# A change to a kernel

A Trainium2 kernel in raw Bass. Each change is traced through the code before it is run; then its result is given, and at the end why.

## The inputs

From the reference program:

~~~python
D_MODEL = 2048
BATCH = 1
SEQ = 256
DEPTH = 1
N_HEADS = 16
HEAD_DIM = 128
D_ATTN = N_HEADS * HEAD_DIM
MOBA_BLOCK = 256
MOBA_TOPK = 3
Q_CHUNK = 16
ROPE_THETA = 500000.0
ROT_DIM = HEAD_DIM // 4
D_RNN = 2048
N_RNN_BLOCKS = 16
RNN_BLOCK = D_RNN // N_RNN_BLOCKS
CONV_WIDTH = 4
LRU_C = 8.0
MEM_LEN = 256
MEM_HEADS = 4
MEM_HEAD_DIM = 128
D_MEM = MEM_HEADS * MEM_HEAD_DIM
D_FF = -(-8 * D_MODEL // (3 * 256)) * 256
IN_WIDTH = 2 * D_RNN + 3 * D_ATTN + 2 * D_MODEL
RMS_EPS = 1e-6
NEG_INF = -1e30
kernel_name = "hawk_moba_gated_hybrid"
_drawn_inputs = setup_inputs
def setup_inputs(seed: int = 0) -> dict:
    key = jax.random.key(seed)
    ks = jax.random.split(key, 32)
    f32 = jnp.float32
    def nrm(k, shape, fan_in):
        return jax.random.normal(k, shape, f32) * (fan_in ** -0.5)
    def gain(k, shape):
        return 1.0 + 0.02 * jax.random.normal(k, shape, f32)
    def bias(k, shape):
        return 0.01 * jax.random.normal(k, shape, f32)
    L = DEPTH
    x = jax.random.normal(ks[0], (BATCH, SEQ, D_MODEL), f32)
    mem = jax.random.normal(ks[1], (BATCH, MEM_LEN, D_MODEL), f32)
    offset = jax.random.randint(ks[2], (BATCH, 1), 0, 1024, dtype=jnp.int32)
    positions = (offset + jnp.arange(SEQ, dtype=jnp.int32)[None, :]).astype(jnp.int32)
    a_init = jax.random.uniform(ks[3], (L, D_RNN), f32, 0.9, 0.999)
    lru_lambda = jnp.log(a_init) - jnp.log1p(-a_init)
    return {
        "x": x,
        "mem": mem,
        "positions": positions,
        "norm_mix_g": gain(ks[4], (L, D_MODEL)),
        "w_in": nrm(ks[5], (L, D_MODEL, IN_WIDTH), D_MODEL),
        "conv_w": nrm(ks[6], (L, CONV_WIDTH, D_RNN), CONV_WIDTH),
        "conv_b": bias(ks[7], (L, D_RNN)),
        "lru_w_a": nrm(ks[8], (L, N_RNN_BLOCKS, RNN_BLOCK, RNN_BLOCK), RNN_BLOCK),
        "lru_b_a": bias(ks[9], (L, D_RNN)),
        "lru_w_i": nrm(ks[10], (L, N_RNN_BLOCKS, RNN_BLOCK, RNN_BLOCK), RNN_BLOCK),
        "lru_b_i": bias(ks[11], (L, D_RNN)),
        "lru_lambda": lru_lambda,
        "w_rnn_proj": nrm(ks[12], (L, D_RNN, D_MODEL), D_RNN),
        "w_attn_proj": nrm(ks[13], (L, D_ATTN, D_MODEL), D_ATTN),
        "w_mix_out": nrm(ks[14], (L, D_MODEL, D_MODEL), D_MODEL),
        "norm_xq_g": gain(ks[15], (L, D_MODEL)),
        "norm_mem_g": gain(ks[16], (L, D_MODEL)),
        "w_xq": nrm(ks[17], (L, D_MODEL, D_MEM), D_MODEL),
        "w_xkv": nrm(ks[18], (L, D_MODEL, 2 * D_MEM), D_MODEL),
        "w_xo": nrm(ks[19], (L, D_MEM, D_MODEL), D_MEM),
        "norm_ffn_g": gain(ks[20], (L, D_MODEL)),
        "w_ffn_gate": nrm(ks[21], (L, D_MODEL, D_FF), D_MODEL),
        "w_ffn_up": nrm(ks[22], (L, D_MODEL, D_FF), D_MODEL),
        "w_ffn_down": nrm(ks[23], (L, D_FF, D_MODEL), D_FF),
        "norm_final_g": gain(ks[24], (D_MODEL,)),
    }
def setup_inputs(seed=0):
    import zlib
    import numpy as np
    out = dict(_drawn_inputs(seed))
    spreads = {}
    factors = {'norm_mix_g': 7.397,
     'conv_b': 7.219,
     'lru_b_a': 8.0,
     'lru_b_i': 8.0,
     'norm_xq_g': 8.0,
     'norm_mem_g': 8.0,
     'norm_ffn_g': 16.387,
     'norm_final_g': 8.076}
    for name, (base, spread) in spreads.items():
        noise = np.random.default_rng([zlib.crc32(name.encode()), seed]).standard_normal(out[name].shape)
        drawn = base * np.exp(spread * noise) if base else spread * noise
        out[name] = __import__('jax').numpy.asarray(drawn.astype(out[name].dtype))
    for name, factor in factors.items():
        out[name] = (out[name] * factor).astype(out[name].dtype)
    return out
~~~

## The kernel

This version passes the check below. Parts that the changes do not touch are left out, as marked.

~~~python
import numpy as np
import concourse.bass as bass
from concourse import mybir
from contextlib import ExitStack
F32 = mybir.dt.float32
F32R = mybir.dt.float32r
I32 = mybir.dt.int32
ALU = mybir.AluOpType
ACT = mybir.ActivationFunctionType
AX = mybir.AxisListType.X
P = 128
SEQ, D, F, MEM = 256, 2048, 5632, 256
TT = SEQ // P
GW = 512
KG = D // GW
NB = GW // P
KT = D // P
R = 4
LEAD = R
CK = 2
CG = KT // CK
WARM_UP = 7
EPS = 1e-6
ATT_SCALE = float(P) ** -0.5
FA, FB = 6, 5
ROT = 16
IN_COLS = {"xr": 0, "yr": D, "q": 2 * D, "k": 3 * D, "v": 4 * D, "g_rnn": 5 * D, "g_attn": 6 * D}
GELU_C = 0.7978845608028654
TWO_PI = 6.283185307179586
MAGIC = 12582912.0
PI_PARTS = [6.25, 0.03125, 0.0019340515136718750]
PI_PARTS.append(TWO_PI - sum(PI_PARTS))
STAGES = ["rnn_in", "rnn_out", "attn_in", "attn_out", "mix", "cross", "cross_out", "up_a", "down_a", "up_b", "down_b"]
_CH = [3 * KG * CG, KG * CG, 4 * KG * CG, KG * CG, KG * CG, 3 * CG, KG * 2, 2 * FA * CG, KG * FA * 2, 2 * FB * CG, KG * FB * 2]
_GR = [3 * KG, KG, 4 * KG, KG, KG, 3, KG, 2 * FA, KG, 2 * FB, KG]
CH0 = {s: sum(_CH[:i]) for i, s in enumerate(STAGES)}
GR0 = {s: sum(_GR[:i]) for i, s in enumerate(STAGES)}
CHUNKS = sum(_CH)
X_SIGNALS = [0, 1, 2, 4, 6]
OUT_PARTS = [slice(0, GW), slice(GW, D - GW), slice(D - GW, D)]
CW, CB, BA, BI, LAM = 0, 4, 5, 6, 7
def build(nc, dram):
    ctx = ExitStack()
    with ctx:
        sems = {}
        def sem(name):
            if name not in sems:
                sems[name] = ctx.enter_context(nc.semaphore(name))
            return sems[name]
        K1 = 1024
        total = 207 * K1
        ctx.enter_context(nc.sbuf_tensor("arena", [P, total], mybir.dt.uint8))
        arena = nc.sbuf_base - total
        top = [0]
        def region(size):
            top[0] += size
            assert top[0] <= total
            return arena + top[0] - size
        def at(name, offset, shape, dt=F32):
            return nc.alloc_sbuf_tensor_at(name, [P] + shape, dt, offset=offset)
        def new(name, shape, dt=F32):
            size = 4 * int(np.prod(shape))
            return at(name, region((size + 31) // 32 * 32), shape, dt)
# ... lines 64 to 68 left out
        U, V, G, S = region(32 * K1), region(32 * K1), region(16 * K1), region(16 * K1)
# ... lines 70 to 76 left out
        rgate = at("r_gate", U + 8 * K1, [NB, SEQ])
        igate = at("i_gate", U + 12 * K1, [NB, SEQ])
        decay = at("lru_decay", U + 16 * K1, [NB, SEQ])
# ... lines 80 to 83 left out
        qtok = at("q_tok", U + 4 * K1, [TT, GW])
        vtok = at("v_tok", U + 8 * K1, [TT, GW])
        kT = at("k_T", U + 12 * K1, [NB, SEQ])
        qT = at("q_T", U + 16 * K1, [NB, SEQ])
        prob = at("prob", U + 20 * K1, [NB, 3 * P])
        probT = at("prob_T", U + 26 * K1, [NB, 3 * P])
        cprob = at("cross_prob", U + 20 * K1, [TT, NB, MEM])
        gated = at("gated_rnn", G, [TT, D])
        xres = at("x_res", G, [TT, D])
        sig_attn = at("sig_attn", S, [TT, D])
        cprobT = at("cross_prob_T", S, [MEM // P, NB, SEQ])
        chi = at("cross_hi", S + 8 * K1, [NB, SEQ], F32R)
        clo = at("cross_lo", S + 12 * K1, [NB, SEQ], F32R)
        gate_tok = at("gate_tok", S, [TT, GW])
        silu = at("silu_tok", S + 4 * K1, [TT, GW])
        arena_of = [region(4 * K1), region(4 * K1)]
        stage = [at(f"stage{n}", arena_of[n], [TT, GW]) for n in range(2)]
        sq_sum, sq_next = at("square_sums_T", arena_of[0], [NB, SEQ]), at("squares_T", arena_of[1], [NB, SEQ])
        LW = region(8 * K1)
        lw = [at("lru_w0", LW, [2, NB, P]), at("lru_w1", LW + 4 * K1, [2, NB, P])]
        gain_final = at("gain_final", LW, [D])
        PAD = region(4 * NB * (4 + SEQ))
        xTp = at("conv_in_T", PAD, [NB, 4 + SEQ])
        junk = at("junk", PAD, [TT, GW])
        consts = new("consts", [P + 2 * P + ROT])
        ident, mask, inv_freq = consts[:, 0:P], consts[:, P:3 * P], consts[:, 3 * P:3 * P + ROT]
        xT_in = at("x_T_in", U + 16 * K1, [KT, SEQ])
        sq_late = [at(f"x_squares_T{n}", U + (8 + 4 * n) * K1, [NB, SEQ]) for n in range(2)]
        x_gained = at("x_gained_T", U, [NB, SEQ])
        memT_in = at("mem_T_in", S, [KT, MEM])
        table = new("params", [12, KT])
        params, gains = table[:, 0:8], table[:, 8:12]
        neg_ba, half_bi, neg_sp8 = new("neg_b_a", [KT]), new("half_b_i", [KT]), new("neg_8_softplus", [KT])
        pj = [new("block_params0", [8, NB]), new("block_params1", [8, NB])]
        pos_i, pos_f = new("pos_i", [TT], I32), new("pos_f", [TT])
        rope = new("rope_tmp", [5, TT, ROT])
        cos, sin = new("cos", [TT, NB, ROT]), new("sin", [TT, NB, ROT])
        rt = new("rope_products", [4, TT, NB, ROT])
        sp = new("softplus_tmp", [4, KT])
        pw, ones, warm = new("minus_half", [TT]), new("ones", [1]), new("unused", [1])
        ss = {n: new("ss_" + n, [TT, KG]) for n in ("x1", "x2", "x3")}
        ss.update({n: new("ss_" + n, [TT]) for n in ("x", "mem")})
        var = {n: new("var_" + n, [TT]) for n in ss}
        rstd = {n: new("rstd_" + n, [TT]) for n in ss}
        hrstd = {n: new("hrstd_" + n, [TT]) for n in ss}
        smax, nmax = new("smax", [TT, NB]), new("nmax", [TT, NB])
        psum_, rsum = new("prob_sum", [TT, NB]), new("prob_rsum", [TT, NB])
        gps = [ctx.enter_context(nc.psum_tensor(f"group{p}", [P, TT, GW], F32)) for p in range(2)]
        side = [ctx.enter_context(nc.psum_tensor(f"side{p}", [P, NB, SEQ], F32)) for p in range(2)]
# ... lines 133 to 137 left out
        START = 1
        def slot_of(n, i=0, per=0):
            return n % R, n // R + i * (per // R)
        def buf_of(g, i=0, per=0):
            return g % 2, g // 2 + i * (per // 2)
        def wait_product(engine, end, i=0, per=0):
            s, used = slot_of(end - 1, i, per)
            engine.wait_ge(w_used[s], START + used + 1)
        def wait_taken(engine, g, i=0, per=0):
            p, before = buf_of(g, i, per)
            engine.wait_ge(taken[p], START + before + 1)
        block = ctx.enter_context(nc.Block())
        @block.sync
        def _(sync):
            def load(n, i, per, w, row, col):
                s, before = slot_of(n, i, per)
                sync.wait_ge(w_ready[s], START + before)
                sync.dma_start(raw[:, s], w[row:row + CK * P, bass.ds(col, GW)].rearrange("(k p) n -> p k n", p=P))\
                    .then_inc(raw_full[s], 16)
            def group(n, i, per, w, col, rows_=KT, row0=0):
                for c in range(rows_ // CK):
                    load(n + c, i, per, w, row0 + c * CK * P, col)
            w_in = dram["w_in"]
            with sync.Fori(0, KG // 2) as i:
                for h in range(2):
                    n = CH0["rnn_in"] + h * 3 * CG
                    j = 2 * i + h
                    for m, name in enumerate(("xr", "yr", "g_rnn")):
                        group(n + m * CG, i, 6 * CG, w_in, IN_COLS[name] + j * GW)
                        if name == "xr":
                            sync.wait_ge(sem(f"lru_z{h}"), START + i)
                            for a, gate in enumerate(("lru_w_a", "lru_w_i")):
                                sync.dma_start(lw[h][:, a], dram[gate][bass.ds(j * NB, NB), :, :].rearrange("n k m -> k n m"))\
# ... lines 171 to 200 left out
        def _(pool):
            G_ = nc.gpsimd
            G_.memset(ones[:, :], 1.0)
            G_.memset(pw[:, :], -0.5).then_inc(sem("pw_set"), 1)
            pool.wait_ge(sem("pw_set"), 1)
            chain = [0]
            def then(inst):
                chain[0] += 1
                inst.then_inc(sem("pool_chain"), 1)
                pool.wait_ge(sem("pool_chain"), chain[0])
            def root_of(name):
                pool.wait_ge(sem("var_" + name), 1)
                G_.tensor_tensor(rstd[name][:, :], var[name][:, :], pw[:, :], ALU.pow).then_inc(sem("rstd_" + name), 1)
            def square(x, j):
                then(G_.tensor_tensor((sq_sum if j == 0 else sq_next)[:, :, :], x, x, ALU.mult))
                if j > 0:
                    then(G_.tensor_tensor(sq_sum[:, :, :], sq_sum[:, :, :], sq_next[:, :, :], ALU.add))
            def add_tiles():
                for half in (NB // 2, NB // 4):
                    then(G_.tensor_tensor(sq_sum[:, 0:half, :], sq_sum[:, 0:half, :], sq_sum[:, half:2 * half, :], ALU.add))
            def rstd_of_mean(name):
                pool.wait_ge(sem(name + "_mean"), 1)
                then(G_.tensor_scalar(var[name][:, :], ss[name][:, :], EPS, None, ALU.add))
                then(G_.tensor_tensor(rstd[name][:, :], var[name][:, :], pw[:, :], ALU.pow))
                G_.tensor_scalar(hrstd[name][:, :], rstd[name][:, :], 0.5, None, ALU.mult).then_inc(sem("rstd_" + name), 1)
            pool.wait_ge(sem("series_arg"), 1)
            w, w2, acc = sp[:, 0, :], sp[:, 3, :], neg_sp8[:, :]
            then(G_.tensor_scalar(acc, w2, 1.0 / 15, 1.0 / 13, ALU.mult, ALU.add))
            for k in (11, 9, 7, 5, 3, 1):
                then(G_.tensor_tensor(acc, acc, w2, ALU.mult))
                then(G_.tensor_scalar(acc, acc, 1.0 / k, None, ALU.add))
            then(G_.tensor_tensor(acc, acc, w, ALU.mult))
            then(G_.tensor_scalar(acc, acc, -16.0, None, ALU.mult))
            then(G_.tensor_tensor(acc, acc, sp[:, 2, :], ALU.add))
            pool.dma_start(consts[:, :], dram["consts"]).then_inc(sem("consts_loaded"), 16)
            def square_of(j, squares):
                pool.wait_ge(sem(f"xT_loaded{j}"), 16)
                return G_.tensor_tensor(squares[:, :, :], xT_in[:, j * NB:(j + 1) * NB, :], xT_in[:, j * NB:(j + 1) * NB, :], ALU.mult)
            square_of(0, sq_sum)
            pool.wait_ge(sem(f"xT_loaded{KG - 1}"), 16)
            G_.tensor_tensor(x_gained[:, :, :], xT_in[:, KT - NB:KT, :], gains[:, 0, KT - NB:KT].unsqueeze(2).to_broadcast([P, NB, SEQ]), ALU.mult)\
                .then_inc(sem("x_gained"), 1)
            then(square_of(1, sq_next))
            for j, squares in ((1, sq_next), (2, sq_late[0]), (3, sq_late[1])):
                if j >= 2:
                    pool.wait_ge(sem("x_squared"), j - 1)
                then(G_.tensor_tensor(sq_sum[:, :, :], sq_sum[:, :, :], squares[:, :, :], ALU.add))
            add_tiles()
            pool.sem_inc(sem("x_squares"), 1)
            def block_params(i, h):
                pool.wait_ge(sem(f"rnn_lo{h}"), START + i)
                j4 = (2 * i + h) * NB
                G_.tensor_copy(pj[h][:, 0:CB + 1, :], params[:, 0:CB + 1, bass.ds(j4, NB)])
                for row, src in ((BA, neg_ba), (BI, half_bi), (LAM, neg_sp8)):
                    last = G_.tensor_copy(pj[h][:, row, :], src[:, bass.ds(j4, NB)])
                last.then_inc(sem(f"pj_ready{h}"), 1)
            for h in range(2):
                block_params(0, h)
            rstd_of_mean("x")
            for h in range(2):
                block_params(1, h)
            for j in range(KG):
                cols = slice(j * GW, (j + 1) * GW)
                pool.wait_ge(sem("merged"), j + 1)
                pool.dma_start(xres[:, :, cols], dram["x"][:, cols].rearrange("(t p) n -> p t n", p=P)).then_inc(sem("xres_loaded"), 16)
            pool.dma_start(gain_final[:, :], dram["norm_final_g"].partition_broadcast(P)).then_inc(sem("gain_final_loaded"), 16)
            pool.wait_ge(sem("merged_T"), KG)
            pool.wait_ge(sem("memT_loaded"), 16)
            for j in range(KG):
# ... lines 270 to 275 left out
            for tt in range(TT):
                pool.wait_ge(sem("var_x3"), tt + 1)
                G_.tensor_tensor(rstd["x3"][:, tt:tt + 1], var["x3"][:, tt:tt + 1], pw[:, 0:1], ALU.pow).then_inc(sem("rstd_x3"), 1)
        @block.tensor
        def _(pe):
            for signal in (*w_used, *(sem(f"lru_z{h}") for h in range(2))):
                pe.sem_inc(signal, START)
            def gemm(n, g, i, per_n, per_g, xh, xl, tiles):
                p, before = buf_of(g, i, per_g)
                for c in range(tiles // CK):
                    yield c
                    if c == 0:
                        pe.wait_ge(taken[p], START + before)
                    s, used = slot_of(n + c, i, per_n)
                    pe.wait_ge(w_ready[s], START + used + 1)
                    for k in range(CK):
                        kt = c * CK + k
                        for tt in range(TT):
                            tok = slice(tt * P, (tt + 1) * P)
                            first, end = kt == 0, kt == tiles - 1
                            nc.tensor.matmul(gps[p][:, tt, :], xh[:, kt, tok], whi[:, s, k, :], start=first, stop=False)
                            nc.tensor.matmul(gps[p][:, tt, :], xh[:, kt, tok], wlo[:, s, k, :], start=False, stop=False)
                            last = nc.tensor.matmul(gps[p][:, tt, :], xl[:, kt, tok], whi[:, s, k, :], start=False, stop=end)
                    last.then_inc(w_used[s], 1)
            def transpose(src, dst, done):
                for k in range(NB):
                    for tt in range(TT):
                        last = nc.tensor.transpose(dst[:, k, tt * P:(tt + 1) * P], src[:, tt, k * P:(k + 1) * P], ident)
                last.then_inc(sem(done), 1)
            def square_sums(name, out):
                pe.wait_ge(sem(name + "_squares"), 1)
                for tt in range(TT):
                    last = nc.tensor.matmul(out[:, tt:tt + 1], sq_sum[:, 0, tt * P:(tt + 1) * P], ones[:, 0:1], start=True, stop=True)
                last.then_inc(sem(name + "_sums"), 1)
# ... lines 310 to 312 left out
            with pe.Fori(0, KG // 2) as i:
                for h in range(2):
# ... lines 315 to 321 left out
                    for c in gemm(n + CG, g + 1, i, 6 * CG, 6, xhi, xlo, KT):
                        if c == 1:
                            pe.wait_ge(sem("consts_loaded"), 16)
                            wait_taken(pe, g, i, 6)
                            transpose(rtok, side[0], "xr_T")
                        if c == 5:
                            pe.wait_ge(sem(f"lw_full{h}"), 32 * (i + 1))
                            pe.wait_ge(sem("conv_done"), j + 1)
                            for a in range(2):
                                for b in range(NB):
                                    last = nc.tensor.matmul(side[a][:, b, :], lw[h][:, a, b, :], conv[:, b, :], start=True, stop=True)
                            last.then_inc(sem(f"lru_z{h}"), 1)
                    for c in gemm(n + 2 * CG, g + 2, i, 6 * CG, 6, xhi, xlo, KT):
                        if c == 2:
                            wait_taken(pe, g + 1, i, 6)
                            pe.wait_ge(sem("r_exp"), j + 1)
                            transpose(rtok, side[0], "yr_T")
            with pe.Fori(0, KG // 2) as i:
                for h in range(2):
                    for c in gemm(CH0["rnn_out"] + h * CG, GR0["rnn_out"] + h, i, 2 * CG, 2, vhi, vlo, KT):
                        if c == 0 and h == 0:
                            pe.wait_ge(sem("rnn_lo0"), START + KG // 2)
                            pe.wait_ge(sem("rnn_lo1"), START + KG // 2 - 1)
                        if c == 6 and h == 0:
                            pe.wait_ge(sem("rnn_lo1"), START + KG // 2)
            with pe.Fori(0, KG) as j:
                n, g = CH0["attn_in"], GR0["attn_in"]
                for c in gemm(n, g, j, 4 * CG, 4, xhi, xlo, KT):
                    pass
                for c in gemm(n + CG, g + 1, j, 4 * CG, 4, xhi, xlo, KT):
                    if c == 2:
# ... lines 353 to 384 left out
            def merge_T(j):
                pe.wait_ge(sem("merged"), j + 1)
                transpose(stage[j % 2], side[j % 2], "merged_T")
            def res_T(name, g, j):
                wait_taken(pe, g)
                transpose(xres[:, :, j * GW:(j + 1) * GW], side[j % 2], name + "_T")
# ... lines 391 to 453 left out
            def inner_T():
                transpose(stage[0], side[0], "inner_T")
            for part, groups in (("a", FA), ("b", FB)):
                n, g = CH0["up_" + part], GR0["up_" + part]
                def pair(j, tail, first=False):
                    for c in gemm(n, g, j, 2 * CG, 2, xhi, xlo, KT):
                        if c == 2:
                            tail()
                        if c in (4, 6) and part == "a" and first:
                            pe.wait_ge(sem("x2_lo"), KG - 1 if c == 4 else KG)
                    for c in gemm(n + CG, g + 1, j, 2 * CG, 2, xhi, xlo, KT):
                        pass
                def tail_first():
                    if part == "a":
                        res_T("x2", GR0["cross_out"] + KG - 1, KG - 1)
                done = 0 if part == "a" else FA
                def tail_inner(j):
                    wait_taken(pe, g - 1, j, 2)
                    inner_T()
# ... lines 473 to 478 left out
                def down(i, h, first):
                    for c in gemm(nd + h * groups * 2, gd + h, i, groups * 4, 2, inner_hi, inner_lo, groups * NB):
                        if first and c == 2:
                            tail_inner(groups)
                        if first and c == 6:
                            pe.wait_ge(sem("inner_lo"), done + groups)
# ... lines 485 to 489 left out
        def _(act):
            def splits(n, count, i=0, per=0):
                for c in range(count):
                    yield c
                    m = n + c + LEAD
                    if m < CHUNKS:
                        s, used = slot_of(m, i, per)
                        act.wait_ge(raw_full[s], 16 * (used + 1))
                        act.wait_ge(w_used[s], START + used)
                        nc.scalar.activation(whi[:, s], raw[:, s], ACT.Copy).then_inc(hi_ready[s], 1)
            def evac(g, end, i, per_g, per_n, dst, scale, func):
                p, _ = buf_of(g)
                wait_product(act, end, i, per_n)
                for tt in range(TT):
                    last = nc.scalar.activation(dst[tt], gps[p][:, tt, :], func, scale=scale[:, tt:tt + 1])
                last.then_inc(taken[p], 1)
            def toks(x):
                return [x[:, tt, :] for tt in range(TT)]
            def copy(dst, src, ready, value, done):
                act.wait_ge(sem(ready), value)
                nc.scalar.activation(dst, src, ACT.Copy).then_inc(sem(done), 1)
            def gained_hi(src, gain, dst_hi, j, ready, value, done, signal_after=()):
                act.wait_ge(sem(ready), value)
                for b in range(NB):
                    kt = j * NB + b
                    last = nc.scalar.activation(dst_hi[:, kt, :], src[:, b, :], ACT.Copy, scale=gains[:, gain, kt:kt + 1])
                    if b == NB - 1 or b in signal_after:
                        last.then_inc(sem(done), 1)
            def mean_of(name, sums, value=1):
                act.wait_ge(sem(name + "_sums"), value)
                nc.scalar.activation(ss[name][:, :], sums, ACT.Copy, scale=1.0 / D).then_inc(sem(name + "_mean"), 1)
            squared = [0]
            def squares(src, name, j):
                if squared[0]:
                    act.wait_ge(sem("squared"), squared[0])
                for tt in range(TT):
                    last = nc.scalar.activation(junk[:, tt, :], src[:, tt, j * GW:(j + 1) * GW], ACT.Square, accum_out=ss[name][:, tt, j:j + 1])
                last.then_inc(sem("squared"), 1)
                squared[0] += 1
            def load_xT(q):
                act.dma_start(xT_in[:, q * NB:(q + 1) * NB, :], dram["x_T"][:, q * NB:(q + 1) * NB, :]).then_inc(sem(f"xT_loaded{q}"), 16)
            act.dma_start(table[:, :, :], dram["params"]).then_inc(sem("params_loaded"), 16)
            load_xT(0)
            load_xT(1)
            act.wait_ge(sem("pw_set"), 1)
            nc.scalar.activation(warm[:, :], ones[:, :], ACT.Exp)
            act.wait_ge(sem("neg_abs_lam"), 1)
            nc.scalar.activation(sp[:, 1, :], sp[:, 0, :], ACT.Exp).then_inc(sem("exp_lam"), 1)
            load_xT(2)
            load_xT(3)
            act.dma_start(pos_i[:, :], dram["positions"].rearrange("(t p) -> p t", p=P), allow_slow_non_contiguous=True)\
                .then_inc(sem("pos_loaded"), 16)
            def first_hi(s):
                act.wait_ge(raw_full[s], 16)
                nc.scalar.activation(whi[:, s], raw[:, s], ACT.Copy).then_inc(hi_ready[s], 1)
# ... lines 545 to 556 left out
            with act.Fori(0, KG // 2) as i:
                for h in range(2):
# ... lines 559 to 563 left out
                    for c in splits(n + CG, CG, i, 6 * CG):
                        if c == 0:
                            act.wait_ge(sem("rstd_x"), 1)
                            evac(g, n + CG, i, 6, 6 * CG, toks(rtok), rstd["x"], ACT.Copy)
                        if c == 1:
                            copy(xTp[:, :, 4:], side[0][:, :, :], "xr_T", j + 1, "xr_T_sb")
                            act.wait_ge(sem("xr_T_sb"), j + 1)
                            act.wait_ge(sem(f"pj_ready{h}"), i + 1)
                            for b in range(NB):
                                last = nc.scalar.activation(conv[:, b, :], xTp[:, b, 4:], ACT.Identity, scale=pj[h][:, CW + 3, b:b + 1],
                                                            bias=pj[h][:, CB, b:b + 1])
                            last.then_inc(sem("conv_tap3"), 1)
                        if c == 5:
                            act.wait_ge(sem(f"lru_z{h}"), START + i + 1)
                            for b in range(NB):
                                last = nc.scalar.activation(igate[:, b, :], side[1][:, b, :], ACT.Tanh, scale=0.5, bias=pj[h][:, BI, b:b + 1])
                            last.then_inc(sem("i_tanh"), 1)
                            for b in range(NB):
                                last = nc.scalar.activation(rgate[:, b, :], side[0][:, b, :], ACT.Exp, scale=-1.0, bias=pj[h][:, BA, b:b + 1])
                            last.then_inc(sem("r_exp"), 1)
                        if c == 6:
                            act.wait_ge(sem("r_exp"), j + 1)
                            nc.scalar.activation(rgate[:, :, :], rgate[:, :, :], ACT.Ln, bias=1.0).then_inc(sem("r_log"), 1)
                            act.wait_ge(sem("r_log"), j + 1)
                            nc.scalar.activation(rgate[:, :, :], rgate[:, :, :], ACT.Exp, scale=-1.0).then_inc(sem("r_gate"), 1)
                    for c in splits(n + 2 * CG, CG, i, 6 * CG):
                        if c == 0:
                            evac(g + 1, n + 2 * CG, i, 6, 6 * CG, toks(rtok), rstd["x"], ACT.Copy)
                            act.wait_ge(sem("r_gate"), j + 1)
                            for b in range(NB):
                                last = nc.scalar.activation(decay[:, b, :], rgate[:, b, :], ACT.Exp, scale=pj[h][:, LAM, b:b + 1])
                            last.then_inc(sem("a"), 1)
                            act.wait_ge(sem("a"), j + 1)
                            for b in range(NB):
                                last = nc.scalar.activation(rgate[:, b, :], rgate[:, b, :], ACT.Tanh, scale=pj[h][:, LAM, b:b + 1])
                            last.then_inc(sem("a_tanh"), 1)
                        if c == 2:
                            copy(yT[:, :, :], side[0][:, :, :], "yr_T", j + 1, "y_T")
                            nc.scalar.activation(ysq[:, :, :], side[0][:, :, :], ACT.Square).then_inc(sem("y2"), 1)
                        if c == 3:
                            act.wait_ge(sem("one_less_a2"), j + 1)
                            nc.scalar.activation(root[:, :, :], root[:, :, :], ACT.Sqrt, scale=-0.25).then_inc(sem("root"), 1)
                        if c == 4:
                            act.wait_ge(sem("gelu_arg"), j + 1)
                            nc.scalar.activation(gelu[:, :, :], gelu[:, :, :], ACT.Tanh, scale=GELU_C * 0.044715).then_inc(sem("gelu_tanh"), 1)
                        if c == 6:
                            act.wait_ge(sem("rnn_val"), j + 1)
                            nc.scalar.activation(vhi[:, bass.ds(j * NB, NB), :], yT[:, :, :], ACT.Copy, scale=0.5).then_inc(sem("rnn_hi"), 1)
                        if c == CG - 1:
                            evac(g + 2, n + 3 * CG, i, 6, 6 * CG, [gated[:, tt, bass.ds(j * GW, GW)] for tt in range(TT)], hrstd["x"], ACT.Tanh)
# ... lines 614 to 618 left out
            nc.scalar.activation(rope[:, 2], rope[:, 0], ACT.Sin)
            nc.scalar.activation(rope[:, 3], rope[:, 0], ACT.Sin, scale=0.5).then_inc(sem("sines"), 1)
            with act.Fori(0, KG) as j:
                n, g = CH0["attn_in"], GR0["attn_in"]
# ... lines 623 to 642 left out
                for c in splits(n + 3 * CG, CG, j, 4 * CG):
# ... lines 644 to 650 left out
                    if c == 5:
                        act.wait_ge(sem("attn_o"), j + 1)
                        nc.scalar.activation(vhi[:, bass.ds(j * NB, NB), :], side[0][:, :, :], ACT.Copy).then_inc(sem("attn_hi"), 1)
                    if c == CG - 1:
                        evac(g + 3, n + 4 * CG, j, 4, 4 * CG, [sig_attn[:, tt, bass.ds(j * GW, GW)] for tt in range(TT)], hrstd["x"], ACT.Tanh)
            def merge_hi(j):
                act.wait_ge(sem("merged_T"), j + 1)
                nc.scalar.activation(mhi[:, j * NB:(j + 1) * NB, :], side[j % 2][:, :, :], ACT.Copy, scale=0.5).then_inc(sem("merged_hi"), 1)
            for j in range(KG):
                for c in splits(CH0["attn_out"] + j * CG, CG):
# ... lines 661 to 686 left out
            for c in splits(n + 2 * CG, CG):
# ... lines 688 to 699 left out
                if c == 7:
                    act.wait_ge(sem("cprob_T_ps"), 1)
                    nc.scalar.activation(cprobT[:, 0], side[0][:, :, :], ACT.Copy).then_inc(sem("cprob_T0"), 1)
                    wait_product(act, n + 3 * CG)
                    nc.scalar.activation(vtok[:, 0, :], gps[buf_of(g + 2)[0]][:, 0, :], ACT.Copy, scale=rstd["mem"][:, 0:1]).then_inc(sem("cv0"), 1)
                    for half in range(2):
                        two = slice(2 * half, 2 * half + 2)
# ... lines 707 to 713 left out
            for part, groups in (("a", FA), ("b", FB)):
                n, g = CH0["up_" + part], GR0["up_" + part]
                done = 0 if part == "a" else FA
                def inner_split(j):
                    act.wait_ge(sem("inner_T"), done + j)
                    nc.scalar.activation(inner_hi[:, bass.ds((j - 1) * NB, NB), :], side[0][:, :, :], ACT.Copy).then_inc(sem("inner_hi"), 1)
                def pair(j, tail):
                    for c in splits(n, CG, j, 2 * CG):
# ... lines 722 to 733 left out
                def tail_first():
                    if part == "a":
                        gained_hi(side[1], 3, xhi, KG - 1, "x2_T", KG, "x2_hi")
                        squares(xres, "x2", KG - 1)
# ... lines 738 to 755 left out
        def _(dve):
            V_ = nc.vector
            for signal in (*w_ready, *taken, *(sem(f"rnn_lo{h}") for h in range(2))):
                dve.sem_inc(signal, START)
            def splits(n, count, i=0, per=0):
                for c in range(count):
                    yield c
                    m = n + c + LEAD
                    if m < CHUNKS:
                        s, used = slot_of(m, i, per)
                        dve.wait_ge(hi_ready[s], used + 1)
                        V_.tensor_tensor(wlo[:, s], raw[:, s], whi[:, s].bitcast(F32), ALU.subtract).then_inc(w_ready[s], 1)
            chain = [0]
            def then(inst):
                chain[0] += 1
                inst.then_inc(sem("vector_chain"), 1)
                dve.wait_ge(sem("vector_chain"), chain[0])
            def gained_lo(src, gain, hi, lo, j, name):
                dve.wait_ge(sem(name + "_hi"), j + 1)
                for b in range(NB):
                    kt = j * NB + b
                    last = V_.scalar_tensor_tensor(lo[:, kt, :], src[:, b, :], gains[:, gain, kt:kt + 1], hi[:, kt, :].bitcast(F32), ALU.mult, ALU.subtract)
                last.then_inc(sem(name + "_lo"), 1)
            def variance(name):
                dve.wait_ge(sem("squared"), KG * ORDER[name])
                then(V_.tensor_reduce(var[name][:, :], ss[name][:, :, :], AX, ALU.add))
                V_.tensor_scalar(var[name][:, :], var[name][:, :], 1.0 / D, EPS, ALU.mult, ALU.add).then_inc(sem("var_" + name), 1)
            ORDER = {"x1": 1, "x2": 2, "x3": 3}
            def halve(name):
                dve.wait_ge(sem("rstd_" + name), 1)
                then(V_.tensor_scalar(hrstd[name][:, :], rstd[name][:, :], 0.5, None, ALU.mult))
            def lo_prologue():
                dve.wait_ge(sem("params_loaded"), 16)
                then(V_.tensor_scalar(sp[:, 1, :], params[:, LAM, :], -1.0, None, ALU.mult))
                V_.tensor_scalar(sp[:, 2, :], sp[:, 1, :], 0.0, -8.0, ALU.max, ALU.mult)
                V_.tensor_tensor(sp[:, 0, :], params[:, LAM, :], sp[:, 1, :], ALU.min).then_inc(sem("neg_abs_lam"), 1)
                V_.tensor_scalar(neg_ba[:, :], params[:, BA, :], -1.0, None, ALU.mult)
                V_.tensor_scalar(half_bi[:, :], params[:, BI, :], 0.5, None, ALU.mult)
                dve.wait_ge(sem("exp_lam"), 1)
                e, w, w2 = sp[:, 1, :], sp[:, 0, :], sp[:, 3, :]
                then(V_.tensor_scalar(w, e, 2.0, None, ALU.add))
                then(V_.reciprocal(w2, w))
                then(V_.tensor_tensor(w, e, w2, ALU.mult))
                V_.tensor_tensor(w2, w, w, ALU.mult).then_inc(sem("series_arg"), 1)
                def first_lo(s):
                    dve.wait_ge(hi_ready[s], 1)
                    V_.tensor_tensor(wlo[:, s], raw[:, s], whi[:, s].bitcast(F32), ALU.subtract).then_inc(w_ready[s], 1)
                def first_x_lo(kts, count):
                    dve.wait_ge(sem("x_hi"), count)
                    for kt in kts:
                        last = V_.scalar_tensor_tensor(xlo[:, kt, :], xT_in[:, kt, :], gains[:, 0, kt:kt + 1], xhi[:, kt, :].bitcast(F32), ALU.mult, ALU.subtract)
                    last.then_inc(sem("x_lo"), 1)
                first_lo(0)
                first_x_lo(range(CK), 1)
                first_x_lo(range(CK, NB), 2)
                first_lo(1)
                first_lo(2)
                first_x_lo(range(NB, 2 * NB), 3)
                first_lo(3)
                first_x_lo(range(2 * NB, 3 * NB), 4)
                dve.wait_ge(sem("x_hi"), 5)
                V_.tensor_tensor(xlo[:, KT - NB:KT, :], x_gained[:, :, :], xhi[:, KT - NB:KT, :].bitcast(F32), ALU.subtract).then_inc(sem("x_lo"), 1)
            V_.memset(xTp[:, :, :], 0.0).then_inc(sem("pad_zero"), 1)
            lo_prologue()
            with dve.Fori(0, KG // 2) as i:
                for h in range(2):
                    j = 2 * i + h
                    n = CH0["rnn_in"] + h * 3 * CG
                    for c in splits(n, CG, i, 6 * CG):
                        pass
                    for c in splits(n + CG, CG, i, 6 * CG):
                        if c == 1:
                            dve.wait_ge(sem("conv_tap3"), j + 1)
                            for tap in (2, 1, 0):
                                if tap < 2:
                                    dve.wait_ge(sem(f"conv_tap{tap + 1}"), j + 1)
                                for b in range(NB):
                                    last = V_.scalar_tensor_tensor(conv[:, b, :], xTp[:, b, 1 + tap:1 + tap + SEQ], pj[h][:, CW + tap, b:b + 1],
                                                                   conv[:, b, :], ALU.mult, ALU.add)
                                last.then_inc(sem(f"conv_tap{tap}" if tap else "conv_done"), 1)
                        if c == 6:
                            dve.wait_ge(sem("i_tanh"), j + 1)
                            dve.wait_ge(sem("conv_done"), j + 1)
                            V_.scalar_tensor_tensor(igate[:, :, :], igate[:, :, :], 1.0, conv[:, :, :], ALU.add, ALU.mult).then_inc(sem("ix"), 1)
                    for c in splits(n + 2 * CG, CG, i, 6 * CG):
                        if c == 1:
                            dve.wait_ge(sem("a"), j + 1)
                            V_.tensor_tensor(root[:, :, :], decay[:, :, :], decay[:, :, :], ALU.mult).then_inc(sem("a2"), 1)
                            dve.wait_ge(sem("a2"), j + 1)
                            dve.wait_ge(sem("a_tanh"), j + 1)
                            V_.scalar_tensor_tensor(root[:, :, :], root[:, :, :], 1.0, rgate[:, :, :], ALU.add, ALU.mult).then_inc(sem("one_less_a2"), 1)
                        if c == 3:
                            dve.wait_ge(sem("y_T"), j + 1)
                            dve.wait_ge(sem("y2"), j + 1)
                            V_.scalar_tensor_tensor(gelu[:, :, :], ysq[:, :, :], 1.0 / 0.044715, yT[:, :, :], ALU.add, ALU.mult).then_inc(sem("gelu_arg"), 1)
                        if c == 4:
                            dve.wait_ge(sem("ix"), j + 1)
# ... lines 853 to 858 left out
                        if c == 5:
                            dve.wait_ge(sem("gelu_tanh"), j + 1)
                            V_.scalar_tensor_tensor(yT[:, :, :], gelu[:, :, :], 1.0, yT[:, :, :], ALU.add, ALU.mult).then_inc(sem("gelu2"), 1)
                            dve.wait_ge(sem("gelu2"), j + 1)
                            dve.wait_ge(sem("scanned"), j + 1)
# ... lines 864 to 876 left out
            for part in PI_PARTS:
                then(V_.scalar_tensor_tensor(rope[:, 0], rope[:, 1], -part, rope[:, 0], ALU.mult, ALU.add))
            V_.tensor_scalar(rope[:, 0], rope[:, 0], 3.1415925, -3.1415925, ALU.min, ALU.max).then_inc(sem("angles"), 1)
            with dve.Fori(0, KG // 2) as i:
                for h in range(2):
# ... lines 882 to 898 left out
            def rotate(x, what, j):
                v = x[:, :, :].rearrange("p t (b d) -> p t b d", d=P)
                x1, x2 = v[:, :, :, 0:ROT], v[:, :, :, ROT:2 * ROT]
                wait_taken(dve, GR0["attn_in"] + (0 if what == "k" else 1), j, 4)
                V_.tensor_tensor(rt[:, 0], x1, cos[:, :, :, :], ALU.mult)
                V_.tensor_tensor(rt[:, 1], x2, sin[:, :, :, :], ALU.mult)
                V_.tensor_tensor(rt[:, 2], x2, cos[:, :, :, :], ALU.mult)
                V_.tensor_tensor(rt[:, 3], x1, sin[:, :, :, :], ALU.mult).then_inc(sem(what + "_rot_products"), 1)
                dve.wait_ge(sem(what + "_rot_products"), j + 1)
                V_.tensor_tensor(x1, rt[:, 0], rt[:, 1], ALU.subtract)
                V_.tensor_tensor(x2, rt[:, 2], rt[:, 3], ALU.add).then_inc(sem(what + "_rot"), 1)
            with dve.Fori(0, KG) as j:
                n = CH0["attn_in"]
# ... lines 912 to 916 left out
                for c in splits(n + 2 * CG, CG, j, 4 * CG):
# ... lines 918 to 925 left out
                    if c == 5:
                        dve.wait_ge(sem("masked"), j + 1)
                        V_.tensor_reduce(smax[:, 0, :], prob[:, :, 0:P], AX, ALU.max)
                        V_.tensor_reduce(smax[:, 1, :], prob[:, :, P:3 * P], AX, ALU.max).then_inc(sem("smax"), 1)
                        dve.wait_ge(sem("smax"), j + 1)
                        V_.tensor_scalar(nmax[:, :, :], smax[:, :, :], -ATT_SCALE, None, ALU.mult).then_inc(sem("neg_max"), 1)
                for c in splits(n + 3 * CG, CG, j, 4 * CG):
                    if c == 0:
# ... lines 934 to 943 left out
            def merge(j):
                p, before = buf_of(GR0["attn_out"] + j)
                cols = slice(j * GW, (j + 1) * GW)
                wait_product(dve, CH0["attn_out"] + (j + 1) * CG)
                wait_taken(dve, GR0["attn_out"] - 1)
                V_.scalar_tensor_tensor(stage[j % 2][:, :, :], sig_attn[:, :, cols], 1.0, gps[p][:, :, :], ALU.add, ALU.mult).then_inc(taken[p], 1)
                dve.wait_ge(taken[p], START + before + 1)
                V_.tensor_tensor(stage[j % 2][:, :, :], stage[j % 2][:, :, :], gated[:, :, cols], ALU.add).then_inc(sem("merged"), 1)
            def merge_lo(j):
                kts = slice(j * NB, (j + 1) * NB)
                dve.wait_ge(sem("merged_hi"), j + 1)
                V_.scalar_tensor_tensor(mlo[:, kts, :], side[j % 2][:, :, :], 0.5, mhi[:, kts, :].bitcast(F32), ALU.mult, ALU.subtract)\
                    .then_inc(sem("merged_lo"), 1)
            def add_group(g, end, j):
                p, _ = buf_of(g)
                cols = slice(j * GW, (j + 1) * GW)
                wait_product(dve, end)
                V_.tensor_tensor(xres[:, :, cols], xres[:, :, cols], gps[p][:, :, :], ALU.add).then_inc(taken[p], 1)
            for j in range(KG):
                for c in splits(CH0["attn_out"] + j * CG, CG):
# ... lines 964 to 988 left out
            for c in splits(n + 2 * CG, CG):
                if c == 2:
                    dve.wait_ge(sem("cscores"), 1)
                    for tt in range(TT):
                        then(V_.tensor_reduce(smax[:, tt, :], side[tt][:, :, :], AX, ALU.max))
                        V_.tensor_scalar(nmax[:, tt, :], smax[:, tt, :], -ATT_SCALE, None, ALU.mult).then_inc(sem("cneg_max"), 1)
                if c in (4, 5):
                    tt = c - 4
# ... lines 997 to 1000 left out
                if c == 7:
# ... lines 1002 to 1004 left out
                    p, _ = buf_of(g + 2)
                    V_.tensor_scalar(vtok[:, 1, :], gps[p][:, 1, :], rstd["mem"][:, 1:2], None, ALU.mult).then_inc(taken[p], 1)
                    for half in range(2):
                        two = slice(2 * half, 2 * half + 2)
# ... lines 1009 to 1016 left out
            for part, groups in (("a", FA), ("b", FB)):
                n, g = CH0["up_" + part], GR0["up_" + part]
                done = 0 if part == "a" else FA
                def inner_rest(j):
                    kts = bass.ds((j - 1) * NB, NB)
                    dve.wait_ge(sem("inner_hi"), done + j)
                    V_.tensor_tensor(inner_lo[:, kts, :], side[0][:, :, :], inner_hi[:, kts, :].bitcast(F32), ALU.subtract)\
                        .then_inc(sem("inner_lo"), 1)
                def pair(j, tail):
# ... lines 1026 to 1028 left out
                    for c in splits(n + CG, CG, j, 2 * CG):
                        if c == 2:
                            wait_taken(dve, g, j, 2)
                            V_.scalar_tensor_tensor(silu[:, :, :], silu[:, :, :], 1.0, gate_tok[:, :, :], ALU.add, ALU.mult).then_inc(sem("silu"), 1)
                        if c == CG - 1:
                            p, _ = buf_of(g + 1)
# ... lines 1035 to 1039 left out
                def tail_first():
                    if part == "a":
                        gained_lo(side[1], 3, xhi, xlo, KG - 1, "x2")
                        variance("x2")
                        halve("x2")
# ... lines 1045 to 1063 left out
            for tt in range(TT):
                V_.tensor_tensor(xres[:, tt, last_group], xres[:, tt, last_group], gps[p][:, tt, :], ALU.add).then_inc(sem("last_added"), 1)
            dve.wait_ge(sem("squared"), 3 * KG - 1)
            for tt in range(TT):
                dve.wait_ge(sem("last_squared"), tt + 1)
                then(V_.tensor_reduce(var["x3"][:, tt:tt + 1], ss["x3"][:, tt, :], AX, ALU.add))
                V_.tensor_scalar(var["x3"][:, tt:tt + 1], var["x3"][:, tt:tt + 1], 1.0 / D, EPS, ALU.mult, ALU.add).then_inc(sem("var_x3"), 1)
            dve.wait_ge(sem("gained"), KG - 1)
            dve.wait_ge(sem("last_added"), TT)
# ... lines 1073 to 1081 left out
NAMES = ["x", "mem", "positions", "norm_mix_g", "w_in", "conv_w", "conv_b", "lru_w_a", "lru_b_a", "lru_w_i", "lru_b_i",
         "lru_lambda", "w_rnn_proj", "w_attn_proj", "w_mix_out", "norm_xq_g", "norm_mem_g", "w_xq", "w_xkv", "w_xo",
         "norm_ffn_g", "w_ffn_gate", "w_ffn_up", "w_ffn_down", "norm_final_g"]
PARAMS = ["conv_b", "lru_b_a", "lru_b_i", "lru_lambda", "norm_mix_g", "norm_xq_g", "norm_mem_g", "norm_ffn_g"]
def constants():
    c = np.zeros((P, 3 * P + ROT), np.float32)
    c[:, 0:P] = np.eye(P)
    c[:, 2 * P:3 * P] = np.where(np.arange(P)[None, :] > np.arange(P)[:, None], -1e30, 0.0)
    c[:, 3 * P:] = np.power(np.float32(500000.0), -np.arange(ROT, dtype=np.float32) / np.float32(ROT))
    return c
def kernel(**inputs):
# ... lines 1093 to 1109 left out
    for name, a in arrays.items():
        tensors[name[3:]] = nc.dram_tensor(name, a.shape, mybir.dt.from_np(a.dtype), kind="ExternalInput").ap()
    tensors["out"] = nc.dram_tensor("out", (SEQ, D), F32, kind="ExternalOutput").ap()
# ... lines 1113 to 1116 left out
~~~

## The check

Each version is built for the chip and then run in the instruction-level simulator with its race detector on. The run must end, and the outputs must be finite and agree with the reference within bounds. A version can fail by a data race, a semaphore race, a deadlock, NaN or inf, wrong values, a read of memory that it has not written, or a refusal by the build. The simulator fills memory that was never written with NaN and refuses most reads of bytes that still belong to an earlier tile. The race detector takes semaphore waits and drains, with what follows from them, as order. Queue order serves between TensorE's matmuls and transposes, except in the row-tile case below; on another engine it does not order a compute instruction's write after an earlier compute instruction's read, whatever the distance. It also counts as data races, when nothing orders them, two engines on one PSUM bank and 32-partition quadrant, reads included; two matmuls from different row tiles of one tiling mode into one bank and quadrant; and two Pool instructions in which different Q7 cores both read or both write the same 16 partitions, the cores being counted from each operand's start partition. A wait on an engine's compute instruction covers its earlier compute instructions. Most reads of SBUF or PSUM bytes last written under another tensor's name are refused, padding included.

## Change 1, to the kernel above

~~~diff
--- before.py
+++ after.py
@@ -96,9 +96,9 @@
         clo = at("cross_lo", S + 12 * K1, [NB, SEQ], F32R)
         gate_tok = at("gate_tok", S, [TT, GW])
         silu = at("silu_tok", S + 4 * K1, [TT, GW])
-        arena_of = [region(4 * K1), region(4 * K1)]
-        stage = [at(f"stage{n}", arena_of[n], [TT, GW]) for n in range(2)]
-        sq_sum, sq_next = at("square_sums_T", arena_of[0], [NB, SEQ]), at("squares_T", arena_of[1], [NB, SEQ])
+        STAGE = [region(4 * K1), region(4 * K1)]
+        stage = [at(f"stage{n}", STAGE[n], [TT, GW]) for n in range(2)]
+        sq_sum, sq_next = at("square_sums_T", STAGE[0], [NB, SEQ]), at("squares_T", STAGE[1], [NB, SEQ])
         LW = region(8 * K1)
         lw = [at("lru_w0", LW, [2, NB, P]), at("lru_w1", LW + 4 * K1, [2, NB, P])]
         gain_final = at("gain_final", LW, [D])
@@ -113,7 +113,7 @@
         memT_in = at("mem_T_in", S, [KT, MEM])
         table = new("params", [12, KT])
         params, gains = table[:, 0:8], table[:, 8:12]
-        neg_ba, half_bi, neg_sp8 = new("neg_b_a", [KT]), new("half_b_i", [KT]), new("neg_8_softplus", [KT])
+        half_bi, neg_sp4 = new("half_b_i", [KT]), new("neg_4_softplus", [KT])
         pj = [new("block_params0", [8, NB]), new("block_params1", [8, NB])]
         pos_i, pos_f = new("pos_i", [TT], I32), new("pos_f", [TT])
         rope = new("rope_tmp", [5, TT, ROT])
@@ -224,13 +224,13 @@
                 then(G_.tensor_tensor(rstd[name][:, :], var[name][:, :], pw[:, :], ALU.pow))
                 G_.tensor_scalar(hrstd[name][:, :], rstd[name][:, :], 0.5, None, ALU.mult).then_inc(sem("rstd_" + name), 1)
             pool.wait_ge(sem("series_arg"), 1)
-            w, w2, acc = sp[:, 0, :], sp[:, 3, :], neg_sp8[:, :]
+            w, w2, acc = sp[:, 0, :], sp[:, 3, :], neg_sp4[:, :]
             then(G_.tensor_scalar(acc, w2, 1.0 / 15, 1.0 / 13, ALU.mult, ALU.add))
             for k in (11, 9, 7, 5, 3, 1):
                 then(G_.tensor_tensor(acc, acc, w2, ALU.mult))
                 then(G_.tensor_scalar(acc, acc, 1.0 / k, None, ALU.add))
             then(G_.tensor_tensor(acc, acc, w, ALU.mult))
-            then(G_.tensor_scalar(acc, acc, -16.0, None, ALU.mult))
+            then(G_.tensor_scalar(acc, acc, -8.0, None, ALU.mult))
             then(G_.tensor_tensor(acc, acc, sp[:, 2, :], ALU.add))
             pool.dma_start(consts[:, :], dram["consts"]).then_inc(sem("consts_loaded"), 16)
             def square_of(j, squares):
@@ -250,8 +250,8 @@
             def block_params(i, h):
                 pool.wait_ge(sem(f"rnn_lo{h}"), START + i)
                 j4 = (2 * i + h) * NB
-                G_.tensor_copy(pj[h][:, 0:CB + 1, :], params[:, 0:CB + 1, bass.ds(j4, NB)])
-                for row, src in ((BA, neg_ba), (BI, half_bi), (LAM, neg_sp8)):
+                G_.tensor_copy(pj[h][:, 0:BA + 1, :], params[:, 0:BA + 1, bass.ds(j4, NB)])
+                for row, src in ((BI, half_bi), (LAM, neg_sp4)):
                     last = G_.tensor_copy(pj[h][:, row, :], src[:, bass.ds(j4, NB)])
                 last.then_inc(sem(f"pj_ready{h}"), 1)
             for h in range(2):
@@ -334,7 +334,8 @@
                     for c in gemm(n + 2 * CG, g + 2, i, 6 * CG, 6, xhi, xlo, KT):
                         if c == 2:
                             wait_taken(pe, g + 1, i, 6)
-                            pe.wait_ge(sem("r_exp"), j + 1)
+                            pe.wait_ge(sem("r_abs"), j + 1)
+                            pe.wait_ge(sem("r_min"), j + 1)
                             transpose(rtok, side[0], "yr_T")
             with pe.Fori(0, KG // 2) as i:
                 for h in range(2):
@@ -579,13 +580,13 @@
                                 last = nc.scalar.activation(igate[:, b, :], side[1][:, b, :], ACT.Tanh, scale=0.5, bias=pj[h][:, BI, b:b + 1])
                             last.then_inc(sem("i_tanh"), 1)
                             for b in range(NB):
-                                last = nc.scalar.activation(rgate[:, b, :], side[0][:, b, :], ACT.Exp, scale=-1.0, bias=pj[h][:, BA, b:b + 1])
-                            last.then_inc(sem("r_exp"), 1)
+                                last = nc.scalar.activation(rgate[:, b, :], side[0][:, b, :], ACT.Abs, bias=pj[h][:, BA, b:b + 1])
+                            last.then_inc(sem("r_abs"), 1)
                         if c == 6:
-                            act.wait_ge(sem("r_exp"), j + 1)
-                            nc.scalar.activation(rgate[:, :, :], rgate[:, :, :], ACT.Ln, bias=1.0).then_inc(sem("r_log"), 1)
-                            act.wait_ge(sem("r_log"), j + 1)
-                            nc.scalar.activation(rgate[:, :, :], rgate[:, :, :], ACT.Exp, scale=-1.0).then_inc(sem("r_gate"), 1)
+                            act.wait_ge(sem("r_min"), j + 1)
+                            nc.scalar.activation(decay[:, :, :], decay[:, :, :], ACT.Exp).then_inc(sem("r_exp"), 1)
+                            act.wait_ge(sem("r_abs"), j + 1)
+                            nc.scalar.activation(rgate[:, :, :], rgate[:, :, :], ACT.Tanh, scale=0.5).then_inc(sem("r_tanh"), 1)
                     for c in splits(n + 2 * CG, CG, i, 6 * CG):
                         if c == 0:
                             evac(g + 1, n + 2 * CG, i, 6, 6 * CG, toks(rtok), rstd["x"], ACT.Copy)
@@ -787,9 +788,8 @@
             def lo_prologue():
                 dve.wait_ge(sem("params_loaded"), 16)
                 then(V_.tensor_scalar(sp[:, 1, :], params[:, LAM, :], -1.0, None, ALU.mult))
-                V_.tensor_scalar(sp[:, 2, :], sp[:, 1, :], 0.0, -8.0, ALU.max, ALU.mult)
+                V_.tensor_scalar(sp[:, 2, :], sp[:, 1, :], 0.0, -4.0, ALU.max, ALU.mult)
                 V_.tensor_tensor(sp[:, 0, :], params[:, LAM, :], sp[:, 1, :], ALU.min).then_inc(sem("neg_abs_lam"), 1)
-                V_.tensor_scalar(neg_ba[:, :], params[:, BA, :], -1.0, None, ALU.mult)
                 V_.tensor_scalar(half_bi[:, :], params[:, BI, :], 0.5, None, ALU.mult)
                 dve.wait_ge(sem("exp_lam"), 1)
                 e, w, w2 = sp[:, 1, :], sp[:, 0, :], sp[:, 3, :]
@@ -833,7 +833,15 @@
                                     last = V_.scalar_tensor_tensor(conv[:, b, :], xTp[:, b, 1 + tap:1 + tap + SEQ], pj[h][:, CW + tap, b:b + 1],
                                                                    conv[:, b, :], ALU.mult, ALU.add)
                                 last.then_inc(sem(f"conv_tap{tap}" if tap else "conv_done"), 1)
+                        if c == 5:
+                            dve.wait_ge(sem(f"lru_z{h}"), START + i + 1)
+                            for b in range(NB):
+                                last = V_.tensor_scalar(decay[:, b, :], side[0][:, b, :], pj[h][:, BA, b:b + 1], 0.0, ALU.add, ALU.min)
+                            last.then_inc(sem("r_min"), 1)
                         if c == 6:
+                            dve.wait_ge(sem("r_tanh"), j + 1)
+                            V_.scalar_tensor_tensor(rgate[:, :, :], rgate[:, :, :], 1.0, decay[:, :, :], ALU.add, ALU.mult).then_inc(sem("r_gate"), 1)
+                        if c == 7:
                             dve.wait_ge(sem("i_tanh"), j + 1)
                             dve.wait_ge(sem("conv_done"), j + 1)
                             V_.scalar_tensor_tensor(igate[:, :, :], igate[:, :, :], 1.0, conv[:, :, :], ALU.add, ALU.mult).then_inc(sem("ix"), 1)
~~~

### Trace

1. The hunks in order.
   - `arena_of` becomes `STAGE`: the same two 4 KiB regions, same tensors.
   - `neg_ba` is dropped; `neg_sp8` becomes `neg_sp4`, shape [KT].
   - Pool series: `acc` is `neg_sp4`, factor -16 becomes -8.
   - `block_params`: rows 0..BA are copied from `params`; BI and LAM follow from `half_bi` and `neg_sp4`.
   - PE: the `yr_T` transpose into `side[0]` waits on `r_abs` and `r_min`.
   - ACT: `Abs` from `side[0]` into `rgate` (`r_abs`); then `Exp` in place on `decay` (`r_exp`) and `Tanh` in place on `rgate` (`r_tanh`).
   - DVE prologue: -8 becomes -4, `neg_ba` write gone.
   - DVE loop: c 5 reads `side[0]` into `decay` (`r_min`); c 6 forms `rgate` (`r_gate`); `ix` moves to c 7.

2. Is the rename harmless? `STAGE` holds the same two `region(4 * K1)` results in the same order, so every later offset is unchanged. `STAGES` is a separate module name. Dropping one [KT] tensor frees 64 bytes, so space only shrinks.

3. Is the arithmetic equal? The old gate was r = 1/(1+exp(-z)), with z = side + b_a. The new one builds (tanh(|z|/2) + 1) * exp(min(z, 0)). For z >= 0 this is 2*sigmoid(z); for z < 0 it is 2*sigmoid(|z|)*exp(z) = 2*sigmoid(z). So `rgate` holds 2r. Row LAM now holds half of the old value: the -8 and the -4 halve both summands of `acc`. The product LAM*rgate, used by `ACT.Exp` and `ACT.Tanh` in the c 0 body, is unchanged. The bias sign is right too: `Abs` adds b_a itself, copied raw because BA = 5 and the slice is 0:6.

4. Are the parameter rows in place before use? Rows 0..5 come from `params`, 6 from `half_bi`, 7 from `neg_sp4`. The increment on the last copy is `pj_ready{h}`, and a wait on it covers the earlier copies. ACT waits `pj_ready{h}` at i + 1 before `conv_tap3`. DVE's new read of `pj[h][:, BA, b:b + 1]` follows its own `dve.wait_ge(sem("conv_tap3"), j + 1)`, so Pool's copies are ordered before it through ACT.

5. Are the new operands legal? `V_.tensor_scalar(decay..., side[0]..., pj..., 0.0, ALU.add, ALU.min)` has one PSUM tensor input, a [P, 1] pointer scalar and an SBUF output, all fp32. The DVE product for `r_gate` has two SBUF inputs, both from partition 0. `Abs` with a [P, 1] bias pointer is an ordinary activation; the Trainium skill's ScalarE page lists abs as filler in every set.

6. Does the chain deadlock? Trip j = 0. PE at c 5 waits `conv_done` >= 1, which DVE raises at c 1, then raises `lru_z0`. DVE at c 5 waits `lru_z0` >= START + 0 + 1 = 2; by then it has split the chunks up to CG + 4 + 4 of the group, so PE is not starved. ACT at c 5 waits the same value, raises `i_tanh` and `r_abs`, runs its split, and at c 6 waits `r_min` >= 1 from DVE's c 5. DVE's split at c 5 needs ACT's `hi_ready`, issued after ACT's c 5 body, which needs nothing from DVE's c 5. DVE at c 6 waits `r_tanh` >= 1, from ACT's c 6. No cycle. For j = 1, h = 1 uses `lru_z1` >= 2; for j = 3, i = 1 the level is 3 and the j-counted ones are 4.

7. `decay` and `rgate` orders. DVE writes `decay`, ACT waits `r_min` and writes it in place, DVE waits `r_tanh`, which covers the earlier `r_exp` instruction, and reads both. `rgate`: ACT `Abs`, then `r_abs`, then `Tanh`, then DVE after `r_tanh`. ACT's later write of `decay` follows `act.wait_ge(sem("r_gate"), j + 1)`. These close. Against the prior trip, DVE's write of `decay` follows its waits on `a2` and `scanned`; part of the scan code is left out.

8. `decay` also lies at U + 16 KiB, over the first 4 KiB of `xT_in`. Could DVE write it on trip 0 before Pool has read `xT_in`? Pool's squares come before `block_params(0, h)` in Pool's stream, and step 4's path through `pj_ready` carries that order to DVE.

9. Who reads `side[0]` between `lru_z` and the `yr_T` transpose? PE writes `side[0]` and `side[1]` in the a, b loops; one `lru_z{h}` increment follows. `side[0]` is [P, 4, 256] fp32, 4 KiB per partition, so two banks: b = 0, 1 in the first, b = 2, 3 in the second. All 128 partitions, so all four quadrants.
   - ACT: four `Tanh` from `side[1]`, then four `rgate[:, b, :], side[0][:, b, :], ACT.Abs`.
   - DVE: four `V_.tensor_scalar(decay[:, b, :], side[0][:, b, :], ...)`.
   
   Both sit behind `lru_z{h}` at START + i + 1. Does anything order one set against the other?

10. Candidates for an order. ACT before DVE: DVE's last cross waits before its c 5 body are `hi_ready` for the c 4 split and `lru_z{h}`. ACT increments that `hi_ready` before entering its c 5 body, so it says nothing about `Abs`. `r_abs` is awaited by PE and by ACT only; DVE meets ACT's c 5 work first at its c 5 split, after these reads. DVE before ACT: `r_min` is awaited by ACT only at c 6, after `Abs`. So neither direction has a wait, on any of the four trips.

11. Does it matter that both only read? The PSUM page of the Trainium skill says ScalarE-read with VectorE-read on one bank and 32-partition quadrant raises `PSUM_COLLISION`, with wrong data. The check counts reads here too. ACT's four `Tanh` ahead of `Abs` make overlap in time likely or unlikely, but they order nothing. In the old code only ACT read `side[0]` in this window.

12. The rest, briefly. `ix` at c 7 is still before its waiter at c 4 of the next group. PE's wait for both `r_abs` and `r_min` keeps the transpose from overwriting `side[0]` early. `neg_ba` and `neg_sp8` have no other printed use.

13. Forecast: values, levels and lifetimes hold, and the one fault is the unordered pair of PSUM readers, ACT's `Abs` and DVE's `tensor_scalar` on both banks of `side[0]`, met on the first trip j = 0. The race detector should report it there as a PSUM bank conflict.

Verdict before the run: it fails with a data race (chance of passing: 4 in 100).

### Result

The version failed with a data race.

~~~text
PsumBankConflict: PSUM bank conflict (core 0): Activation READ(side0) and the earlier DVE READ(side0) both use PSUM bank 4, partitions 0-31, and nothing orders them: the earlier instruction is DVE instruction #53 and engine Activation is only synchronized with DVE instructions through #47.
Prior Instruction I-8406 : DVE TensorScalarPtr out=[dt.float32@lru_decay_65_set+256:[[1024, 128], [1, 256]]] in=[dt.float32@side0_set+256:[[1024, 128], [1, 256]], dt.float32@block_params0_103_set+21:[[32, 128], [1, 1]], 0] op0=AluOpType.add reverse0=False op1=AluOpType.min reverse1=False apply_transpose=False is_tensor_scalar_addr=False is_scalar_tensor_tensor=False is_tensor_tensor_scan=False negate_second_output=False 
Current Instruction I-6784 : ACT Activation out=[dt.float32@r_gate_63_set:[[1024, 128], [1, 256]]] in=[dt.float32@side0_set:[[1024, 128], [1, 256]], dt.float32@block_params0_103_set+20:[[32, 128], [1, 1]], 1, 0] func=ActivationFunctionType.Abs 
~~~

## Trying a fix

Steps 9 to 11 found this fault. PSUM bank 4 holds b = 0 and 1 of `side[0]`: `Abs` (I-6784) reads b = 0, and the earlier DVE `tensor_scalar` (I-8406) reads b = 1. Activation is synchronized only through DVE #47, not #53. A wait on `r_abs` before DVE's four reads supplies the order.

~~~diff
--- before.py
+++ after.py
@@ -836,4 +836,5 @@
                         if c == 5:
                             dve.wait_ge(sem(f"lru_z{h}"), START + i + 1)
+                            dve.wait_ge(sem("r_abs"), j + 1)
                             for b in range(NB):
                                 last = V_.tensor_scalar(decay[:, b, :], side[0][:, b, :], pj[h][:, BA, b:b + 1], 0.0, ALU.add, ALU.min)
~~~

`r_abs` rises after the last `Abs`, once per trip, so level j + 1 orders all four ACT reads before DVE's. ACT's c 5 body needs nothing from DVE's c 5, and DVE's split there already needs an `hi_ready` raised after `Abs`, so no cycle appears. ACT's wait on `r_min` comes only at c 6. The remaining risk is a hidden fault in `decay` or `rgate` reuse, or in left-out lines; it looks small. Chance of passing: 92 in 100.

The patched version passed the check.

The run confirms that the patched version has no race left on `side[0]` and that the order through `r_abs` closes no cycle; it was not run on a chip. The patch cures the fault and keeps the whole change. It gives up any overlap of DVE's four reads with ACT's `Tanh` and `Abs` at c 5. DVE's `lru_z{h}` wait is now implied by `r_abs`, a harmless leftover. No other printed place needs mending.

## Why change 1 failed

The deciding rule, that two engines may not be unordered on one PSUM bank and quadrant even for two reads, stands in the check and on the Trainium skill's PSUM page. Before the change, ACT alone read `side[0]` there. That page measured `PSUM_COLLISION` and wrong data for overlapping ScalarE and VectorE reads, so on a chip overlapping reads here can end so; this kernel was not run there.

The trace in hindsight. Steps 9 to 11 decided it, and the results bear them out. Recounting gives 4 KiB per partition, two banks, `b` 0 and 1 in the first, as step 9 has it; the message's bank 4 fits, after four banks of `gps`.

Step 7's order of `decay` against the prior trip rests partly on left-out scan lines. Step 13 places the fault on the first trip; the message names `block_params0`, so h = 0, which makes that likely without printing the trip. The patched version keeps the 2r gate formula and the halved `neg_sp4`, and its outputs agree with the reference, so step 3's arithmetic holds there.

To carry over. When a change gives a second engine its own read of a PSUM tensor, look for an order between the two readers per bank and quadrant, by a direct wait or through other waits; a shared wait on the producer orders neither against the other.
